# A change to a kernel

A Trainium2 kernel in raw Bass. Each change is traced through the code before it is run; then its result is given, and at the end why.

## The inputs

From the reference program:

~~~python
D_MODEL = 1024
BATCH = 1
SEQ = 256
DEPTH = 1
HEAD_DIM = 64
NSA_HEADS = 8
NSA_GROUPS = 2
NSA_REP = NSA_HEADS // NSA_GROUPS
CMP_BLOCK = 32
CMP_STRIDE = 16
CMP_HIDDEN = 256
SEL_BLOCK = 64
SEL_TOPK = 16
NSA_WINDOW = 512
NSA_QBLOCK = 128
SWA_HEADS = 8
SWA_KV_HEADS = 2
SWA_REP = SWA_HEADS // SWA_KV_HEADS
SWA_WINDOW = 128
SWA_QBLOCK = 128
D_FF = 4 * D_MODEL
NUM_BUCKETS = 32
MAX_DISTANCE = 1024
N_BIAS_HEADS = NSA_HEADS + SWA_HEADS
RMS_EPS = 1e-6
NSA_Q_DIM = NSA_HEADS * HEAD_DIM
NSA_KV_DIM = NSA_GROUPS * HEAD_DIM
SWA_Q_DIM = SWA_HEADS * HEAD_DIM
SWA_KV_DIM = SWA_KV_HEADS * HEAD_DIM
IN_SIZES = (NSA_Q_DIM,) + (NSA_KV_DIM,) * 6 + (3 * NSA_HEADS, SWA_Q_DIM, SWA_KV_DIM, SWA_KV_DIM, D_MODEL, D_MODEL)
IN_DIM = int(sum(IN_SIZES))
IN_OFFSETS = tuple(int(o) for o in np.cumsum(IN_SIZES)[:-1])
EPS = 1e-6
POOL_WINDOWS = (2, 4, 8, 16)
POOL_GROUPS = 4
POOL_WIDTH = D_MODEL // 2
POOL_GROUP_DIM = POOL_WIDTH // POOL_GROUPS
DN_HEADS = 8
CONV_WIDTH = 4
def setup_inputs(seed=0):
    out = dict(first_inputs(seed))
    for name, value in second_inputs(seed + 1).items():
        if name != "x":
            out[name + "_2"] = value
    return out
def setup_inputs(seed=0):
    import zlib
    import numpy as np
    out = dict(_drawn_inputs(seed))
    spreads = {}
    factors = {'attn_sinks': 6.288, 'dn_norm_w_2': 4.043, 'ffn_norm_w_2': 2.957}
    for name, (base, spread) in spreads.items():
        noise = np.random.default_rng([zlib.crc32(name.encode()), seed]).standard_normal(out[name].shape)
        drawn = base * np.exp(spread * noise) if base else spread * noise
        out[name] = jnp.asarray(drawn.astype(out[name].dtype))
    for name, factor in factors.items():
        out[name] = (out[name] * factor).astype(out[name].dtype)
    return out
~~~

## The kernel

This version passes the check below. Parts that the changes do not touch are left out, as marked.

~~~python
import concourse.bass as bass
from concourse import mybir
from contextlib import ExitStack
T = 256
D = 1024
UNITS = 457
class Sem:
    def __init__(self, handle):
        self.handle = handle
        self.value = 0
    def add(self, n):
        self.value += n
        return (self, self.value)
class Lane:
# ... lines 15 to 29 left out
    def do(self, fn, after=(), signal=True):
        self.wait(*after)
        if not signal:
# ... lines 33 to 55 left out
        return self.do(lambda e: e.reciprocal(out, in_), after)
    def memset(self, out, v, *after):
        return self.do(lambda e: e.memset(out, v), after)
    def reduce(self, out, in_, op, *after):
        return self.do(lambda e: e.tensor_reduce(out, in_, mybir.AxisListType.X, op), after)
class Act(Lane):
    def act(self, out, in_, func, *after, **kw):
        return self.do(lambda e: e.activation(out, in_, func, **kw), after)
class Pe(Lane):
    def mm(self, out, lhsT, rhs, start, stop, *after, signal=False):
        return self.do(lambda e: e.matmul(out, lhsT, rhs, start=start, stop=stop, skip_group_check=True),
                       after, signal)
    def tr(self, out, in_, ident, *after, signal=False):
        return self.do(lambda e: e.transpose(out, in_, ident), after, signal)
def program(nc, I, out, tap=None):
    F32 = mybir.dt.float32
    F32R = mybir.dt.float32r
    U32 = mybir.dt.uint32
    ALU = mybir.AluOpType
    AF = mybir.ActivationFunctionType
    RR, RW = 4, 3
    LS = RW - 1
    LD = LS + RR
    ctx = ExitStack()
    with ctx:
        sb = lambda name, shape, dt: ctx.enter_context(nc.sbuf_tensor(name, shape, dt))
        sem = lambda name: Sem(ctx.enter_context(nc.semaphore(name)))
        pe, act, dve, pool, sp = Pe(sem("pe")), Act(sem("act")), Vec(sem("dve")), Vec(sem("pool")), Lane(sem("sp"))
        if tap:
            _state["pool"], _state["lanes"] = pool, (pe, act, dve, pool, sp)
        big = sb("big", [128, 32768], F32)
        XH = sb("xh", [128, 8, T], F32R)
        XL = sb("xl", [128, 8, T], F32R)
        GH = sb("gh", [128, 8, T], F32R)
        GL = sb("gl", [128, 8, T], F32R)
        raw = sb("raw", [128, RR, 1024], F32)
        WH = sb("wh", [128, RW, 1024], F32R)
        WL = sb("wl", [128, RW, 1024], F32R)
        ident = sb("ident", [128, 128], F32)
        ones = sb("ones", [128, 128], F32)
        misc = sb("misc", [128, 1412], F32)
        ET = misc[:, 0:512].rearrange("p (n t) -> p n t", n=2)
        GATE = misc[:, 512:768]
        IOTA = misc[:, 768:896]
        RS2 = misc[:, 896:900]
        RS4 = misc[:, 900:902]
        VG = [misc[:, 900:1028], misc[:, 1028:1156], ones[:, :], ident[:, :]]
        TG = misc[:, 1156:1412]
        cols = sb("cols", [128, I["cols"].shape[1]], F32)
        banks = [ctx.enter_context(nc.psum_tensor(f"bank{i}", [128, 512], F32)) for i in range(8)]
        idle = [[] for _ in range(8)]
        class Arena:
            def __init__(self, at, end):
                self.at, self.end = at, end
            def take(self, n, m=None):
                a = big[:, self.at:self.at + n]
                self.at += n
                assert self.at <= self.end, (self.at, self.end)
                return a if m is None else a.rearrange("p (a b) -> p a b", b=m)
        def take_bank(i):
            free = idle[i]
            assert free is not None, f"bank {i} is in use"
            idle[i] = None
            return banks[i], free
        def quad(x):
            return x[:, :].rearrange("p (a b) -> p a b", b=128)
        def flat(x):
            return x.rearrange("p a b -> p (a b)")
        s_const = sem("const")
        s_ident = sem("ident")
        c_ready = sp.dma(cols[:, :], I["cols"], s_const)
        ones_ready = dve.memset(ones[:, :], 1.0)
        act.act(misc[:, 0:1], ones[:, 0:1], AF.Copy, ones_ready)
        COL = {}
        n = 0
        for name, w in (("mix_pre", 8), ("mix_post", 8), ("mlp_pre", 8), ("mlp_post", 8), ("mix2", 8), ("ffn", 8),
                        ("pool_scale", 4), ("conv", 96), ("dn", 1), ("eps", 1), ("mhalf", 1), ("bd", 8), ("atanh", 10)):
            COL[name] = cols[:, n:n + w]
            n += w
        EPS = COL["eps"]
# ... lines 136 to 144 stand in the diff
                self.ahead = LS
                self.share = 0
                self.early = [sem("early0"), sem("early1")]
                self.load_sem = [sem(f"load{i}") for i in range(RR)]
                self.load, self.hi, self.lo, self.done = {}, {}, {}, {}
            def fetch(self, upto):
                while self.got < min(upto, UNITS) and (self.got < RR or self.got - RR in self.lo):
                    v = self.got
                    self.load[v] = []
                    for w in self.cuts(v):
                        s = self.load_sem[v % RR] if w.stop == 1024 else self.early[v]
                        self.load[v].append(sp.dma(raw[:, v % RR, w], I["wst"][v][:, w], s, self.lo.get(v - RR)))
                    self.got += 1
            def split(self, upto):
                while self.cut < min(upto, UNITS) and (self.cut < RW or self.cut - RW in self.done):
                    v = self.cut
                    w_free = self.done.get(v - RW)
                    self.hi[v], self.lo[v] = [], []
                    for n, w in enumerate(self.cuts(v)):
                        x, h = raw[:, v % RR, w], WH[:, v % RW, w]
                        self.hi[v].append(act.act(h, x, AF.Copy, self.load[v][n], w_free))
                        own = w.stop - w.start - self.share
                        for lane, c in ((dve, slice(0, own)), (pool, slice(own, own + self.share))):
                            if c.start < c.stop:
                                self.lo[v].append(lane.tt(WL[:, v % RW, w][:, c], x[:, c], h[:, c].bitcast(F32),
                                                          ALU.subtract, self.load[v][n], self.hi[v][n], w_free))
                    self.cut += 1
            def cuts(self, v):
                return [slice(0, 512), slice(512, 1024)] if v < 2 else [slice(0, 1024)]
            def take(self):
                v = self.used
                self.used += 1
                self.fetch(v + LD + 1)
                self.split(v + self.ahead + 1)
                self.fetch(v + LD + 1)
                assert v < self.cut
                self.v = v
                return v, WH[:, v % RW, :], WL[:, v % RW, :], self.hi[v], self.lo[v]
        st = Stream()
        sides = []
        soon = []
        pending = []
        turns = [1]
        mains = [[0, 1, 2], 0]
        current = [None]
        place = [0]
        def tick():
            place[0] += 1
            for s in list(sides):
                if next(s, "end") == "end":
                    sides.remove(s)
        def later(n, fn):
            soon.append([n, fn])
        def flush():
            while pending:
                pending.pop(0)()
        def run_soon():
            for job in soon:
                job[0] -= 1
            while soon and soon[0][0] <= 0:
                soon.pop(0)[1]()
        def unit(parts, evac, hooks=None, at=0, hold=False):
            n = place[0] = 0
            if at == 0 and not hold:
                run_soon()
                flush()
            for _ in parts:
                n += 1
                if hooks and n in hooks:
                    hooks[n]()
                if n == at:
                    run_soon()
                    flush()
                if n <= turns[0]:
                    tick()
            for _ in range(n, turns[0]):
                tick()
            if not hold:
                flush()
            pending.append(evac)
# ... lines 225 to 242 left out
        def products(outs, free, x, ready, nk=8, k0=0, first=True, last=True, end=None):
            v, wh, wl, h_ok, l_ok = st.take()
            groups = len(outs)
            for g, o in enumerate(outs):
                for k in range(nk):
# ... lines 248 to 253 left out
                    t = pe.mm(o, b, xh, False, last and k == nk - 1, l_ok, signal=k == nk - 1 and g == groups - 1)
# ... lines 255 to 258 left out
        def two_products(oa, ob, free, x, ready, end):
            two = [(o, st.take()) for o in (oa, ob)]
            for k in range(8):
                xh, xl = x(k)
                c = slice(k * 128, k * 128 + 128)
                for o, (v, wh, wl, h_ok, l_ok) in two:
# ... lines 265 to 268 left out
                    t = pe.mm(o, wl[:, c], xh, False, k == 7, l_ok, signal=k == 7)
# ... lines 270 to 274 left out
        def tile(evac, x, ready, **kw):
            i = main_bank()
            b, free = take_bank(i)
            end = {}
            def ev():
                idle[i] = [evac(b[:, 0:T], end["t"])]
            unit(products([b[:, 0:T]], free, x, ready, end=end), ev, **kw)
        def scaled_by(stat, name):
            def spread():
                tok[name] = stat.into(RSB)
            return {"hooks": {1: stat.sums, 4: spread}, "at": 4}
        def tiles(evacs, x, ready, pair=True, stat=None, name=None):
            kw = scaled_by(stat, name) if stat else {}
            if pair:
                ia, ib = main_bank(), main_bank()
                (ba, fa), (bb, fb) = take_bank(ia), take_bank(ib)
                end = []
                def ev():
                    idle[ia] = [evacs[0](ba[:, 0:T], end[0])]
                    idle[ib] = [evacs[1](bb[:, 0:T], end[1])]
# ... lines 295 to 303 left out
        class Stat:
            def __init__(self, bank, n, *free, lane=None, ring=None, alone=1):
                self.alone, self.own = alone, []
                self.ring = ring or [SQ[:, i, :] for i in range(SQN)]
                self.bank, self.n, self.free, self.c = bank, n, list(free), 0
# ... lines 309 to 325 left out
            def sums(self, scale=None):
                b, free = take_bank(self.bank)
                for tile in range(2):
                    ts = slice(128 * tile, 128 * tile + 128)
                    o = b[:, tile:tile + 1]
                    pe.mm(o, ACC[:, ts], ones[:, 0:1], True, False, free, self.sum, ones_ready)
                    for n, (s, a) in enumerate(self.own):
                        t = pe.mm(o, s[:, ts], ones[:, 0:1], False, n == len(self.own) - 1, a,
                                  signal=n == len(self.own) - 1)
# ... lines 335 to 341 left out
            def spread(self):
                b = banks[self.bank]
                for tile in range(2):
                    t = pe.mm(b[:, T + 128 * tile:T + 128 * tile + 128],
                              RS2[:, 2 + tile:3 + tile].broadcast_to([128, 128]), ident[:, :], True, True, self.t,
                              tok["ident"], signal=True)
                return b[:, T:2 * T], t
            def into(self, dst, *after):
                rs, t = self.spread()
                a = act.act(dst, rs, AF.Copy, t, *after)
                idle[self.bank] = [a]
# ... lines 353 to 358 left out
        SQ = A.take(SQN * T, T)
        TMP = A.take(1024, T)
# ... lines 361 to 366 left out
        def scaled_side(gain, rs_name, name, free, last=None, pace=1):
# ... lines 368 to 372 left out
            for c in range(9):
# ... lines 374 to 381 left out
                for _ in range(pace):
# ... lines 383 to 428 left out
        S = [A.take(512, T) for i in range(NS_)]
# ... lines 430 to 442 left out
        stat = Stat(7, 8, ring=[SQ[:, i, :] for i in range(3)] + [TMP[:, i, :] for i in range(4)])
# ... lines 444 to 455 left out
        for c in range(8):
            stat.add(H[:, c, :], x_ok[c])
        def bias_side():
            VB = flat(QS)[0:16, 0:384]
            b, free = take_bank(6)
            t = pe.mm(b[0:16, 0:384], RELB, ONEH, True, True, free, bias_ok, signal=True)
            t = dve.tt(VB, b[0:16, 0:384], BMASK, ALU.add, t, bias_ok)
            idle[6] = [t]
# ... lines 464 to 497 left out
        def compress_side():
# ... lines 499 to 511 left out
            b, free = take_bank(7)
            for i, (w, x, which, ok) in enumerate(((W1K, CX, "w1k", "xkc"), (W1V, CV, "w1v", "xvc"))):
                for j in range(16):
                    while (which, j // 4) not in tok:
                        yield
                    t = pe.mm(b[0:30, T * i:T * i + T], x[:, j, :], w[:, j, :], j == 0, j == 15, free, tok[ok],
                              tok[which, j // 4], signal=j == 15)
# ... lines 519 to 525 left out
            for i in range(4):
                t = pe.tr(b[:, 32 * i:32 * i + 30], HTM[:, 128 * i:128 * i + 128], ident[0:30, 0:30], t, tok["ident"],
                          signal=i == 3)
# ... lines 529 to 531 left out
            for i in range(2):
                k = pe.mm(b[:, 128:158], W2K[:, i, :], HID[:, i, :], i == 0, i == 1, t, l1_ok, signal=True)
            for i in range(2):
                v = pe.mm(b[0:30, 160:224], HID[:, 2 + i, :], W2V[:, i, :], i == 0, i == 1, signal=True)
# ... lines 536 to 539 left out
            v = pe.mm(b[:, 256:320], SEL, VCS, True, True, v, signal=True)
# ... lines 541 to 544 left out
            idle[7] = [t, tok["kct"]]
        o_ok = [None, None]
        def compressed_side():
# ... lines 548 to 550 left out
            for tile in range(2):
# ... lines 552 to 554 left out
                for g in range(2):
                    bank, free = take_bank(6 + g)
                    r = slice(64 * g, 64 * g + 64)
                    sc = bank[:, 0:64].rearrange("p (a b) -> p a b", b=16)[:, :, 0:15]
                    for c in range(4):
                        t = pe.mm(sc[:, c, :], QN[r, c, ts], KCT[r, 15 * g:15 * g + 15], True, True, free,
                                  tok["kct"], tok[f"qn{c}"], signal=c == 3)
                    masked[g] = dve.tt(SC[:, tile, :, :].rearrange("p (c g) n -> p g c n", g=2)[:, g, :, 0:15], sc,
                                       m[:, :, 0:15].broadcast_to([128, 4, 15]), ALU.add, t)
                    idle[6 + g] = [masked[g]]
# ... lines 565 to 578 left out
            for tile in range(2):
                b, free = take_bank(6 + tile)
                t = pe.tr(b[:, 0:128], SC[:, tile, :, :].rearrange("p a b -> p (a b)"), ident[:, :], t1[tile],
                          pad_ok, tok["ident"], free, signal=True)
                done.append(act.act(PCT[tile], b[:, 0:128], AF.Copy, t, tok["w1"]))
            yield
            for tile in range(2):
                b = banks[6 + tile]
                t = pe.mm(b[:, :], PCT[tile], BDV.rearrange("p a b -> p (a b)"), True, True, done[tile], tok["bdv"],
                          signal=True)
                done[tile] = dve.tt(OA[:, tile, :, :], b[:, :].rearrange("p (a b) -> p a b", b=64),
                                    ST[:, tile, 3, :, None].broadcast_to([128, 8, 64]), ALU.mult, t, sc_ok[tile])
                idle[6 + tile] = [done[tile]]
# ... lines 592 to 601 left out
        def a_scores(s):
            tile, kind, c, g, heads, q, k, v, n, run = geometry(s)
            b, free = take_bank(3 + s % 2)
            r = slice(64 * g, 64 * g + 64)
            for i in range(2):
                cc = c // 2 * 2 + i
                t = pe.mm(b[:, T * i:T * i + n], q[r, cc, 128 * tile:128 * tile + 128], k[r, 0:n], True, True, free,
                          tok[("qn", "qn", "qs")[kind] + str(cc)], tok[("ks", "kw", "kk")[kind]], signal=i == 1)
            exps[s] = t
        def a_bias(s):
            tile, kind, c, g, heads, q, k, v, n, run = geometry(s)
            b = banks[3 + s % 2]
# ... lines 614 to 619 left out
            idle[3 + s % 2] = [t]
# ... lines 621 to 627 left out
        def a_transpose(s):
            tile, kind, c, g, heads, q, k, v, n, run = geometry(s)
            i = (5, 2)[s % 2]
            b, free = take_bank(i)
            for m in range(2 * (tile + 1)):
                t = pe.tr(b[:, 128 * m:128 * m + 128], S[s % NS_][:, m // (tile + 1), 128 * (m % (tile + 1)):
                                                                 128 * (m % (tile + 1)) + 128],
                          ident[:, :], free, exps[s], tok["ident"], signal=m == 2 * tile + 1)
            freed[s] = t
            pts[s] = t
        def a_evac(s):
            tile = steps[s][0]
            i = (5, 2)[s % 2]
            w = 256 * (tile + 1)
            t = act.act(PTS[s % NP_][:, 0:w], banks[i][:, 0:w], AF.Copy, pts[s], pv.get(s - NP_), tok["w1"])
            idle[i] = [t]
            pts[s] = t
        def a_values(s):
            tile, kind, c, g, heads, q, k, v, n, run = geometry(s)
            nb = tile + 1
            i = 6 + run % 2
            free = None
            if c == 0:
                _, free = take_bank(i)
            for m, h in enumerate(heads):
                for j in range(nb):
                    t = pe.mm(banks[i][:, 64 * h:64 * h + 64], PTS[s % NP_][:, (m * nb + j) * 128:(m * nb + j) * 128 + 128],
                              V[:, j, v:v + 64], j == 0, j == nb - 1, free, pts[s], tok["v"],
                              signal=m == 1 and j == nb - 1)
            pv[s] = t
        def a_finish(s):
            tile, kind, c, g, heads, q, k, v, n, run = geometry(s)
            if c < 3:
                return
            i = 6 + run % 2
            r = ST[:, tile, 4 + kind, :]
            if kind == 2:
                e = dve.tt(W8[:, tile, :], NM[:, run, :], NS, ALU.subtract, exps[s])
                e = act.act(W8[:, tile, :], W8[:, tile, :], AF.Exp, e)
                e = dve.tt(SUM[:, run, :], SUM[:, run, :], W8[:, tile, :], ALU.add, e)
                e = dve.recip(r, SUM[:, run, :], e)
            else:
                e = dve.recip(r, SUM[:, run, :], exps[s])
                e = dve.tt(r, r, GS[:, tile, 8 + 8 * kind:16 + 8 * kind], ALU.mult, e, tok["gs"])
            o = banks[i][:, :].rearrange("p (a b) -> p a b", b=64)
            sc = r[:, :, None].broadcast_to([128, 8, 64])
            if kind == 2:
                o_ok[1] = dve.tt(OB[:, tile, :, :], o, sc, ALU.mult, pv[s], e)
                idle[i] = [o_ok[1]]
            else:
                t = dve.tt(TMPO, o, sc, ALU.mult, pv[s], e, o_ok[0])
                idle[i] = [t]
                o_ok[0] = dve.tt(OA[:, tile, :, :], OA[:, tile, :, :], TMPO, ALU.add, t)
                if kind == 0:
                    return
            later(1, lambda: to_features((OA, OB)[kind // 2], 4 * (kind // 2), tile, o_ok[kind // 2], i))
        up_in = {}
        def to_features(src, chunk0, tile, ok, i):
            b, free = take_bank(i)
            for c in range(4):
                t = pe.tr(b[:, 128 * c:128 * c + 128], src[:, tile, 2 * c:2 * c + 2, :].rearrange("p a b -> p (a b)"),
                          ident[:, :], free, ok, signal=c == 3)
            ps = b[:, :].rearrange("p (a b) -> p a b", b=128)
            ts = slice(128 * tile, 128 * tile + 128)
            r = split_into(GH[:, chunk0:chunk0 + 4, ts], GL[:, chunk0:chunk0 + 4, ts], ps, t)
            idle[i] = list(r)
            for c in range(4):
                up_in.setdefault(chunk0 + c, []).extend(r)
        turn_list = []
        s = 0
        while s < len(steps):
            m = 2 if steps[s][0] == 0 else 1
            turn_list.append(list(range(s, s + m)))
            s += m
        stages = [[a_scores], [a_bias], [a_exp], [a_transpose], [a_evac], [a_values], [a_finish]]
        spread = ((4, 5), (2, 3), (1,), (6, 0))
        def attention_side():
            while "qn3" not in tok or "kw" not in tok or "bt" not in tok:
                yield
            n = len(turn_list)
            for turn in range(n + len(stages) - 1):
                while (turn >= 3 and "v" not in tok) or (turn >= 5 and "oc" not in tok) or (turn >= 12 and "qs3" not in tok):
                    yield
                for ks in spread:
                    for k in ks:
                        if 0 <= turn - k < n:
                            for s in turn_list[turn - k]:
# ... lines 715 to 721 stand in the diff
              + [ev_scale(QN[:, c, :], f"qn{c}", "rs1") for c in range(2)], xs, X, stat=stat, name="rs1")
        sides.append(compress_side())
        sides.append(compressed_side())
        for c in range(2, 4):
            tile(ev_scale(QN[:, c, :], f"qn{c}", "rs1"), xs, X)
        sides.append(attention_side())
        st.share = 448
        mains[:] = [[0, 1], 1]
        i0, i1 = 2, 0
        (b0, f0), (b1, f1) = take_bank(i0), take_bank(i1)
        half_rs = dve.ts(HRS, RS2[:, 2:4], 0.5, None, ALU.mult, None, stat.t)
        for u in range(4):
            def parts(u=u):
                v, wh, wl, h_ok, l_ok = st.take()
                for kk in range(2):
                    k = 2 * u + kk
                    w = slice(512 * kk, 512 * kk + 512)
                    for b, f, ts in ((b0, f0, slice(0, 128)), (b1, f1, slice(128, 256))):
                        pe.mm(b[:, :], XH[:, k, ts], wh[:, w], k == 0, False, f if u == 0 else None, h_ok, X[k])
                        pe.mm(b[:, :], XL[:, k, ts], wh[:, w], False, False)
                        t = pe.mm(b[:, :], XH[:, k, ts], wl[:, w], False, k == 7, l_ok, signal=kk == 1)
                        yield
                st.done[v] = tok["tm"] = t
            def ev(u=u):
                if u < 3:
                    return
                r = []
                for tile, (b, i) in enumerate(((b0, i0), (b1, i1))):
                    r += [act.act(V[:, tile, :], b[:, 0:384], AF.Copy, tok["tm"], stat.t, scale=RS2[:, 2 + tile:3 + tile]),
                          act.act(GT[:, tile, :], b[:, 384:408], AF.Tanh, tok["tm"], half_rs,
                                  scale=HRS[:, tile:tile + 1])]
                    idle[i] = r[-2:]
                tok["gs"] = dve.ts(GS, GT, 1.0, 0.5, ALU.add, ALU.mult, r)
                tok["v"] = r
            unit(parts(), ev)
        def ev_gate(dst, name):
            def f(ps, t):
                r = dve.tt(dst, ps, RSB, ALU.mult, t)
                def tanh():
                    tok[name] = act.act(dst, dst, AF.Tanh, r, scale=0.5)
                later(1, tanh)
                return r
            return f
        tile(ev_scale(KK, "kk", "rs1"), xs, X)
        for c in range(4):
            tile(ev_scale(QS[:, c, :], f"qs{c}", "rs1", "vb"), xs, X)
        for c in range(8):
            tile(ev_gate(SA[:, c, :], f"ga{c}"), xs, X)
        for c in range(8):
            tile(ev_gate(SB[:, c, :], f"gb{c}"), xs, X)
        flush()
        tok["x_read"] = st.done[st.v]
        settle()
        while soon:
            run_soon()
        if tap:
            tap("KCT", KCT, tok["kct"])
            tap("OA", OA, o_ok)
            tap("OB", OB, o_ok)
            tap("SA", SA, tok["ga7"])
        st.share = 0
        turns[0] = 1
        mains[:] = [[0, 1, 2], 0]
        Y = QN_QS
        YA, YB_ = flat(TMP[:, 0:2, :]), flat(TMP[:, 2:4, :])
        y_ok = {}
        hold = {}
        def up_pair(i):
            ends = [{}, {}]
            ids = [main_bank(), main_bank()]
            bs = [take_bank(j) for j in ids]
            for n, (gate, chunk0, name) in enumerate(((SA, 0, "ga"), (SB, 4, "gb"))):
                b, free = bs[n]
                def ev(n=n, gate=gate, name=name, b=b):
                    g = flat(gate[:, 2 * i:2 * i + 2, :])
                    a = dve.stt((YA, YB_)[n], g, 1.0, b[:, :], ALU.add, ALU.mult, ends[n]["t"],
                                [tok[name + str(c)] for c in (2 * i, 2 * i + 1)], hold.get("y"))
                    idle[ids[n]] = [a]
                    if n == 0:
                        hold["a"] = a
                        return
                    src = flat(SA[:, 2 * i:2 * i + 2, :])
                    s = dve.tt(src, YA, YB_, ALU.add, a, hold["a"])
                    hold["y"] = s
                    def parts_of_y():
                        h = act.act(flat(XH[:, 2 * i:2 * i + 2, :]), src, AF.Copy, s, tok["x_read"], scale=0.5)
                        l = dve.stt(flat(XL[:, 2 * i:2 * i + 2, :]), src, 0.5,
                                    flat(XH[:, 2 * i:2 * i + 2, :]).bitcast(F32), ALU.mult, ALU.subtract, h,
                                    tok["x_read"])
                        y_ok[2 * i] = y_ok[2 * i + 1] = [h, l]
                    later(1, parts_of_y)
                unit(products([b[:, 0:T], b[:, T:2 * T]], free, gs, up_in, nk=4, k0=chunk0, end=ends[n]), ev)
        for i in range(4):
            up_pair(i)
        g_free = st.done[st.v]
        flush()
        run_soon()
        if tap:
            tap("Y", XH[:, :, :].bitcast(F32), list(y_ok.values()))
        stat = Stat(7, 8)
        def ev_y(c):
            def f(ps, t):
                stat.add(ps, t)
                return act.act(Y[:, c, :], ps, AF.Copy, t)
            return f
        y_end = {}
        def turn(y, gain, gain_next, x_free, soon_=True, scale=None):
            nonlocal stat
            st.ahead = LS
            stat.sums(scale)
            st.split(st.used + RW)
            rs, t = stat.spread()
            old, stat = stat, Stat(6, 8, stat.used, lane=dve)
            m, a, got = {}, {}, {}
            for c in range(9):
                if c < 8:
                    m[c] = dve.stt(y[:, c, :], y[:, c, :], gain[:, c:c + 1], rs, ALU.mult, ALU.mult, t,
                                   y_end.get(c // 2))
                    a[c] = (pool if c else dve).tt(H[:, c, :], H[:, c, :], y[:, c, :], ALU.add, m[c])
                if c:
                    got[c - 1] = unscaled(c - 1, gain_next, a[c - 1], x_free)
            idle[old.bank] = [m[7]]
            def squares():
                for c in range(8):
                    stat.add(H[:, c, :], a[c])
                    yield
                tok["squares"] = True
            if soon_:
                list(squares())
            else:
                sides.append(squares())
            return got, list(a.values())
        tiles([ev_y(c) for c in range(8)], xs, y_ok)
        flush()
        X, h_ok = turn(Y, COL["mix_post"], COL["mlp_pre"], st.done[st.v], soon_=False)
        if tap:
            tap("H1", H, h_ok)
        A = Arena(BASE, 32768)
        QKV = A.take(24 * T, T)
        Q, K, VF = QKV[:, 0:8, :], QKV[:, 8:16, :], QKV[:, 16:24, :]
        SZ = A.take(2048, T)
        GA, GB = A.take(2048, T), A.take(2048, T)
        XA = A.take(1024, T)
        KB = A.take(2048, T)
        DC = A.take(2048, 128)
        LT = A.take(2048, 128)
        TT_AT = A.at
        TT = A.take(2048, 128)
        VB = A.take(2048, 128)
        KD = A.take(1024, 128)
        CT = [A.take(T) for _ in range(3)]
        SM = Arena(A.at, 32768)
        TRI, SUF, NEGM = SM.take(128), SM.take(128), SM.take(128)
        LM = SM.take(384, 128)
        BAW, BAWH, BAWL = SM.take(128), GH[:, 7, 0:128], GL[:, 7, 0:128]
        PW = SM.take(512, 128)
        ALOG, DTB = SM.take(8), SM.take(8)
        B2, G2, E2, U2, V2, NGC, EGC, ESF, RQ, RK, BRK, SS, BE = (SM.take(16, 8) for _ in range(13))
        W2 = SM.take(32, 16)
        INV = SM.take(68, 17)
        R16 = SM.take(64).rearrange("p (g k c) -> p g k c", g=4, k=2)
        T0 = flat(KB).rearrange("p (a b) -> p a b", b=128)
        VN = flat(VF).rearrange("p (a b) -> p a b", b=128)
        BAT = CT[2][0:16, :]
        s_l2 = sem("l2")
        for a, b in ((TRI, I["tri"]), (SUF, I["suf"]), (NEGM, I["negm"]), (LM, I["lmask"]), (BAW, I["baw"]),
                     (ALOG, I["alog"]), (DTB, I["dtb"]), (PW, I["poolw"]), (INV, I["inv"])):
            l2_ok = sp.dma(a, b, s_l2, hold["y"], [t for v in y_ok.values() for t in v])
        hid_ok, hid_free = {}, {}
        HT = [TMP[:, i, :] for i in range(3)]
        ht_free = [None] * 3
        def ev_hidden(n):
            def f(ps, t):
                ht = HT[n % 3]
                e = act.act(ht, ps, AF.Relu, t, ht_free[n % 3], hold.get("y"))
                r = dve.tt(ht, ht, ht, ALU.mult, e)
                later(1, lambda: rest(n, ht, r))
                return e
            return f
        def rest(n, ht, r):
            free = [hid_free.get(n - 8), g_free]
            a = act.act(GH[:, n % 8, :], ht, AF.Copy, r, *free)
            b = dve.tt(GL[:, n % 8, :], ht, GH[:, n % 8, :].bitcast(F32), ALU.subtract, a, *free)
            ht_free[n % 3] = b
            hid_ok[n % 8] = [a, b]
        f_end = [{} for _ in range(4)]
        f_stat = []
        def evac_f(i):
            b = banks[3 + i]
            s = [f_stat[0].add(b[:, T * c:T * c + T], f_end[i]["t"]) for c in range(2)]
            y_end[i] = dve.tt(Y[:, 2 * i:2 * i + 2, :], b[:, :].rearrange("p (a b) -> p a b", b=T),
                              RSA[:, None, :].broadcast_to([128, 2, T]), ALU.mult, s, tok["rs2"])
            idle[3 + i] = [y_end[i]]
        def mlp_out(q):
            for i in range(4):
                b, free = take_bank(3 + i) if q == 0 else (banks[3 + i], None)
# ... lines 918 to 929 left out
        def rs2_side():
            stat.sums()
            yield
            yield
            tok["rs2"] = dve.tt(RSA, RSB, RSB, ALU.mult, stat.into(RSB))
            r = dve.tt(RS4, RS2[:, 2:4], RS2[:, 2:4], ALU.mult, stat.t)
# ... lines 936 to 946 left out
        f_stat.append(Stat(7, 8, stat.used, ht_free, ring=[SQ[:, i, :] for i in range(3)] + [TMP[:, i, :] for i in range(4)],
                           alone=2))
        stat = f_stat[0]
# ... lines 950 to 957 left out
        def side_bank():
            n = 3 + side_at[0] % 4
            side_at[0] += 1
            b, free = take_bank(n)
            return n, b, free
        def quads(lhs, rhs, *after, tr=False):
            n, b, free = side_bank()
            for j in range(4):
                if tr:
                    t = pe.tr(quad(b)[:, j, :], lhs(j), ident[:, :], free, *after, signal=j == 3)
                else:
                    t = pe.mm(quad(b)[:, j, :], lhs(j), rhs(j), True, True, free, *after, signal=j == 3)
# ... lines 970 to 982 left out
        tile(ev_xa(3), xs, X, **scaled_by(stat, "rs3"))
        b7, f7 = take_bank(7)
        def beta_parts():
            for k in range(8):
# ... lines 987 to 989 left out
                tok["ba"] = pe.mm(b7[0:16, 0:T], BAWL[:, w], XH[:, k, :], False, k == 7, signal=k == 7)
# ... lines 991 to 994 left out
        def gates_side():
            t = dve.tt(BAT, b7[0:16, 0:T], RSB[0:16, :], ALU.mult, tok["ba"], tok["rs3"])
            for _ in range(3):
                yield
            for tile in range(2):
                t = pe.tr(b7[:, T + 16 * tile:T + 16 * tile + 16], BAT[:, 128 * tile:128 * tile + 128],
                          ident[0:16, 0:16], t, signal=True)
# ... lines 1002 to 1034 left out
            for _ in range(13):
                yield
            for tile in range(2):
                pe.mm(b7[:, 8 * tile:8 * tile + 8], TRI, G2[:, tile, :], True, True, g)
                d = pe.mm(b7[:, 16 + 8 * tile:24 + 8 * tile], SUF, G2[:, tile, :], True, True, signal=True)
# ... lines 1040 to 1047 left out
            idle[7] = [n, y]
            yield
            for i in range(6):
# ... lines 1051 to 1053 left out
                if 0 < i < 5:
                    n, b, t = tok[f"dm{i - 1}"]
                    t = dve.tt(DC[:, 4 * i - 4:4 * i, :], quad(b), NEGM[:, None, :].broadcast_to([128, 4, 128]), ALU.subtract, t)
                    idle[n] = [t]
# ... lines 1058 to 1097 left out
        def step(n, mm, evac, lag=1):
# ... lines 1099 to 1101 left out
            def second():
                k, b, t = got["x"]
                idle[k] = evac(b, t)
# ... lines 1105 to 1108 left out
        def four_sums(n):
            k, b, free = side_bank()
            for h in range(4):
                for tile in range(2):
                    t = pe.mm(b[:, 4 * tile + h:4 * tile + h + 1], SQ4[:, h, half(tile)], ones[:, 0:1], True, True,
                              free, tok[f"s{(8, 0)[n // 2] + 4 * (n % 2) + h}"], signal=tile == 1)
# ... lines 1115 to 1381 left out
        def pool_side():
            for g in range(4):
# ... lines 1384 to 1398 left out
                for _ in range(8):
                    yield
                i, b, free = side_bank()
                t = pe.mm(b[:, 0:T], PW[:, g, :], x, True, True, free, t, l2_ok, signal=True)
# ... lines 1403 to 1406 left out
                idle[i] = [l]
# ... lines 1408 to 1441 left out
        for i in range(4):
            bi = main_bank()
            b, free = take_bank(bi)
            end = {}
            def ev(i=i, b=b, bi=bi, end=end):
                g = flat(GA[:, 2 * i:2 * i + 2, :])
                a = dve.stt(g, g, 1.0, b[:, :], ALU.add, ALU.mult, end["t"], [tok[f"ga{c}"] for c in range(8)])
                idle[bi] = [a]
# ... lines 1450 to 1483 left out
        stat = Stat(7, 8, og_read, lane=dve)
# ... lines 1485 to 1490 left out
        def mixed_chunk(c):
            X[c] = unscaled(c, COL["ffn"], h_ok[c], og_read)
            stat.add(H[:, c, :], h_ok[c])
# ... lines 1494 to 1504 left out
        XT = [A.take(128) for _ in range(4)]
        CA = [[A.take(256) for _ in range(2)] for _ in range(2)]
# ... lines 1507 to 1520 left out
        def residual_side():
            for tile in range(2):
                for half_ in range(2):
                    b, free = accs[2 * tile + half_]
                    for c in range(4):
                        t = pe.mm(b[:, 128 * c:128 * c + 128], H[:, 4 * half_ + c, 128 * tile:128 * tile + 128],
                                  ident[:, :], c == 0, False, free, list(h_ok.values()), signal=c == 3)
# ... lines 1528 to 1531 left out
        def pair_bank():
            i = pairs[pair_at[0] % len(pairs)]
            pair_at[0] += 1
            b, free = take_bank(i)
            return i, b, free
        def scores(h):
            i, b, free = pair_bank()
            for tile in range(2):
                for k in range(2):
                    t = pe.mm(b[:, 256 * tile + 128 * k:256 * tile + 128 * k + 128],
                              QP[:, 2 * h + k, 128 * tile:128 * tile + 128], KEYS[:, 2 * h + k, :], True, True,
                              free, tok[f"q{2 * h}"], tok[f"q{2 * h + 1}"], l3_ok, signal=tile == 1 and k == 1)
            tok["qp_read"] = t
            def out():
                a = act.act(flat(SC[:, 4 * h:4 * h + 4, :]), b[:, :], AF.Copy, t, mixed)
                idle[i] = [a]
# ... lines 1548 to 1588 left out
        def topk_side():
# ... lines 1590 to 1605 left out
            for _ in range(4):
                yield
            g = act.act(TS, TS, AF.Exp, g)
            for _ in range(8):
# ... lines 1610 to 1614 left out
            for _ in range(4):
                yield
            i, b, free = pair_bank()
            for tile in range(2):
                for n, src in enumerate((FP, FJ)):
                    t = pe.tr(b[:, 256 * n + 128 * tile:256 * n + 128 * tile + 128],
                              src[:, tile, :, :].rearrange("p h k -> p (h k)"), ident[:, :], free,
                              picked, signal=n == 1 and tile == 1)
            for _ in range(3):
                yield
            a = act.act(ET, b[:, :].rearrange("p (n t) -> p n t", n=2), AF.Copy, t)
            idle[i] = [a]
            i, b, free = pair_bank()
            for tile in range(2):
                t = pe.tr(b[:, 128 * tile:128 * tile + 128], TS[:, tile, :, :].rearrange("p h k -> p (h k)"),
                          ident[:, :], free, g, signal=tile == 1)
            for _ in range(3):
                yield
            g = act.act(GATE, b[:, 0:256], AF.Copy, t)
            idle[i] = [g]
# ... lines 1635 to 1638 left out
            for _ in range(8):
# ... lines 1640 to 1653 left out
        tiles([ev_query(u) for u in range(4)], xs, X, stat=stat, name="rs4")
        tile(ev_query(4), xs, X)
        accs += [take_bank(3 + i) for i in range(4)]
# ... lines 1657 to 1672 left out
        def build_side():
# ... lines 1674 to 1686 left out
            def multiply(g):
                i, b, free = pair_bank()
                for j in range(4):
                    vg_free[j] = pe.mm(b[:, 128 * j:128 * j + 128], onehot[g % 4][:, j, 0, :].bitcast(F32), VG[j],
                                       True, True, free, flats[g, j], signal=True)
# ... lines 1692 to 1703 left out
            def fill(g):
                i, b, t, g4, a, n = table[g]
                t0 = 4 * g
                idle[i] = [a]
                assert n == progress[0]
                if n < 128:
                    last["act"] = act.act(ACTS[:, n:128, t0:t0 + 4], g4[:, n:128, :], AF.Copy, t, a, tok["chosen"])
                    idle[i] = [last["act"]]
# ... lines 1712 to 1774 left out
        for n in range(125):
            def up_parts(n=n):
                v, wh, wl, h_ok_, l_ok = st.take()
                s = (n + 4) % 8
                for tile in range(2):
                    a = XH[:, s, 128 * tile:128 * tile + 128]
                    b = XL[:, s, 128 * tile:128 * tile + 128]
                    for half_ in range(2):
                        o, _ = accs[2 * tile + half_]
# ... lines 1784 to 1786 left out
                    for half_ in range(2):
                        o, _ = accs[2 * tile + half_]
                        w = slice(512 * half_, 512 * half_ + 512)
                        t = pe.mm(o[:, :], b, wh[:, w], False, False, signal=half_ == 1)
# ... lines 1791 to 1796 left out
        for tile, half_, n in [(0, 0, 125), (0, 1, 125), (0, 0, 126), (0, 1, 126), (0, 0, 127), (0, 1, 127)] + [
                (1, half_, n) for half_ in range(2) for n in range(125, 128)]:
            v, wh, wl, h_ok_, l_ok = three[n]
            o, _ = accs[2 * tile + half_]
# ... lines 1801 to 1806 left out
            out_ok[tile, half_] = pe.mm(o[:, :], b, wh[:, w], False, n == 127, signal=n == 127)
        for tile in range(2):
            fs = FS[:, 4 * tile:4 * tile + 4]
            (o0, _), (o1, _) = accs[2 * tile:2 * tile + 2]
# ... lines 1811 to 1822 left out
        with nc.Block() as block:
            @block.sync
            def _(e):
                sp.emit(e)
            @block.gpsimd
            def _(e):
                pool.emit(e)
            @block.tensor
            def _(e):
                pe.emit(e)
            @block.scalar
            def _(e):
                act.emit(e)
            @block.vector
            def _(e):
# ... lines 1838 to 1949 left out
~~~

## The check

Each version is built for the chip and then run in the instruction-level simulator with its race detector on. The run must end, and the outputs must be finite and agree with the reference within bounds. A version can fail by a data race, a semaphore race, a deadlock, NaN or inf, wrong values, a read of memory that it has not written, or a refusal by the build. The simulator fills memory that was never written with NaN and refuses most reads of bytes that still belong to an earlier tile.

## Change 1, to the kernel above

~~~diff
--- before.py
+++ after.py
@@ -136,9 +136,11 @@
         MHALF = COL["mhalf"]
         EPS_ = 1e-6
         BD = COL["bd"]
-        def keep_warm(out, n):
-            for _ in range(n):
-                pe.mm(out, ones[:, :], ones[:, :], True, True, ones_ready)
+        def keep_warm(i, n):
+            b, free = take_bank(i)
+            for k in range(n):
+                t = pe.mm(b[:, 0:128], ones[:, :], ones[:, :], True, True, free, ones_ready, signal=k == n - 1)
+            idle[i] = [t]
         class Stream:
             def __init__(self):
                 self.used = self.cut = self.got = 0
@@ -715,7 +717,7 @@
                                 stages[k][0](s)
                     yield
             tok["attn"] = True
-        keep_warm(banks[7][:, 0:128], 10)
+        keep_warm(6, 9)
         turns[0] = 4
         sides.append(bias_side())
         tiles([ev_kc(KC2, "kc"), ev_kc(VC2, "vc"), ev_scale(KS, "ks", "rs1"), ev_scale(KW, "kw", "rs1")]
~~~

### Trace

1. Hunk one rewrites `keep_warm`. It took an output AP and issued `n` unsignalled matmuls. It now takes a bank number, calls `take_bank(i)`, writes `b[:, 0:128]` `n` times, signals only the last matmul and stores its token in `idle[i]`. Hunk two replaces `keep_warm(banks[7][:, 0:128], 10)` by `keep_warm(6, 9)`. The target moves from bank 7 to bank 6, the count from 10 to 9, and the PE semaphore gains one increment.

2. Names and scope. `take_bank`, `idle`, `banks`, `ones` and `ones_ready` are all bound above the definition. `take_bank` returns `banks[i], free` in that order, and the unpack is `b, free`. One call site is printed. Any other call would sit in left-out lines and is not guessed at.

3. Loop by hand with n=9. At k=0 `signal` is False, at k=4 False, and at k=8 it is `8 == 8`, True. So `t` at exit is the token of the ninth matmul; `idle[6] = [t]` therefore holds a real (semaphore, value) pair. `mm` passes `signal` on to `do(..., after, signal)`, whose head is `if not signal:`. Other code, such as `quads`, signals just its last matmul the same way. The earlier eight matmuls are unsignalled.

4. Does one token cover all nine writes? All nine are on the PE queue. The Trainium skill's TensorE page states that matmuls start and complete in program order, so completion of the ninth implies the first eight. Covered.

5. Is bank 6 free at the call? `idle` begins as eight empty lists. The Stat alive here is `Stat(7, 8, ring=...)`, whose constructor only stores the bank; `take_bank(self.bank)` happens in `sums`. The main banks are `[0, 1, 2]`. Nothing printed before the call takes bank 6, though lines 430 to 455 are partly hidden. If a hidden user had released it, `free` would carry its token and the matmuls would wait for it.

6. Who takes bank 6 next? `bias_side` does `take_bank(6)` once sides are ticked. The generator is appended after `keep_warm` returns, so `idle[6]` is `[t]`, not None, and the assert holds. Its matmul to `b[0:16, 0:384]` waits on `free` and `bias_ok`. Could the PE waiting on its own semaphore hang? The increment belongs to an earlier matmul on the same queue, which depends only on `ones_ready` and an earlier `free`, so the value is reached.

7. Stale contents in bank 6: bias uses `True, True`, so start clears the bits and overwrites. The DVE reads exactly `b[0:16, 0:384]`, the written extent, after `t`, and sets `idle[6] = [t]` from the DVE token. `compressed_side` then takes `6 + g` with that token, and its matmuls also start with True. No ones from the warm-up enter a sum.

8. Could the warm-up collide with another engine in bank 6? The first other-engine access is that DVE read, gated by the bias matmul, which completes after the warm-ups in PE order. No overlap in time is possible.

9. Bank 7 loses its warm-up write. Does some read depend on it having been written? `sums` writes `b[:, tile:tile + 1]` starting True, for columns 0 and 1, and the second start clears only bits once the first column's group is over. `spread` writes columns 256 to 511 completely before `into` reads them. In `compress_side` the matmuls write `b[0:30, 0:512]`, then transposes write `b[:, 32*i:32*i+30]`. A whole read of 0:128 would touch columns 30 and 31 of the upper partitions, formerly filled by the warm-up. The reader, lines 529 to 531, is left out; `HID[:, i, :]` feeds a 30-column output `b[:, 128:158]`, which fits a 30-wide read. `compressed_side` slices `[:, :, 0:15]`, so its gaps are not read. No printed line reads an unwritten word.

10. Waits that went away: the old call recorded none in `idle[7]`, so `sums` had no wait from it. Removing those matmuls strips no token. PE values after the new increment are all produced by `add` as the program is built, so later targets shift together.

11. Operands: fp32 `ones` [128,128] on both sides, output 128 fp32 columns in one bank, legal as before. No SBUF is added.

12. Weighing: bookkeeping became stricter, with no cycle and no changed value. The riskiest access is the bias matmul into bank 6 over the warm-up output; it is closed by `idle[i] = [t]` plus PE order and `start=True`. The remaining doubt is the hidden reader in bank 7 and hidden users of bank 6. The forecast is a pass.

Verdict before the run: it passes the check (chance of passing: 90 in 100).

### Result

The version passed the check.

## Why change 1 passed

A near version failed with a data race:

~~~text
PsumBankConflict: PSUM bank conflict (core 0): DVE READ(bank7) and the earlier PE WRITE(bank7) both use PSUM bank 7, partitions 0-31, and nothing orders them: the earlier instruction is PE instruction #1420 and engine DVE is only synchronized with PE instructions through #1410.
Prior Instruction I-3905 :  PE Matmult out=[dt.float32@bank7_set+128:[[512, 128], [1, 128]]] in=[dt.float32@ones_set:[[128, 128], [1, 128]], dt.float32@ones_set:[[128, 128], [1, 128]]] start_tensor_calc=True stop_tensor_calc=True tile_size=(128, 128) tile_position=(0, 0) 
[cut]
~~~

From that version to this one:

~~~diff
--- before.py
+++ after.py
@@ -137,7 +137,9 @@
         EPS_ = 1e-6
         BD = COL["bd"]
-        def keep_warm(out, n):
-            for _ in range(n):
-                pe.mm(out, ones[:, :], ones[:, :], True, True, ones_ready)
+        def keep_warm(i, n):
+            b, free = take_bank(i)
+            for k in range(n):
+                t = pe.mm(b[:, 0:128], ones[:, :], ones[:, :], True, True, free, ones_ready, signal=k == n - 1)
+            idle[i] = [t]
         class Stream:
             def __init__(self):
@@ -716,4 +718,5 @@
                     yield
             tok["attn"] = True
+        keep_warm(6, 9)
         turns[0] = 4
         sides.append(bias_side())
@@ -829,8 +832,6 @@
             st.ahead = LS
             stat.sums(scale)
-            keep_warm(banks[stat.bank][:, T:T + 128], 0)
             st.split(st.used + RW)
             rs, t = stat.spread()
-            keep_warm(banks[stat.bank][:, 128:256], 10)
             old, stat = stat, Stat(6, 8, stat.used, lane=dve)
             m, a, got = {}, {}, {}
~~~

The easiest place to break is the handover of bank 6 from the warm-up matmuls to its next user. `take_bank(i)` marks the bank in use, only the ninth matmul signals, and `idle[i] = [t]` passes that token on. The next printed user, `bias_side`, writes with start True and DVE reads after that matmul's token. The Trainium skill's TensorE page says matmuls complete in program order, so that token covers the warm-ups too.

The near version shows the opposite. In `turn`, `keep_warm(banks[stat.bank][:, 128:256], 10)` came after `stat.spread()` had returned its token. Those ten matmuls were unsignalled and wrote `bank7_set+128`. The message has DVE synchronized through #1410 and the conflicting matmul is #1420, ten later. DVE's read is likely the `dve.stt` on `rs`, which waits on `t` from `spread`; the cut message does not print it.

The columns differ, 128 to 255 against 256 to 511, but the rule, stated by the message and by the skill's PSUM page, is per bank and quadrant.

The old call on bank 7 in the passing kernel was also unsignalled. It was protected because later signalled matmuls in `sums` and `spread` precede the first printed read of that bank in PE order.

The trace in hindsight. Steps 4 and 8 decided it: PE matmuls complete in program order, and the first printed read from another engine waits for a later PE matmul.

Step 9 undercounts with "columns 30 and 31 of the upper partitions". Four transposes of 30 columns at stride 32 leave 30, 31, 62, 63, 94, 95, 126 and 127, eight columns. Its conclusion about printed lines is unaffected.

Steps 5 and 9 left doubts resting on left-out lines, about users of bank 6 and the reader in bank 7. The pass settles both for the simulator. The trace did not compare a warm-up placed before a signalled producer with one placed after it, which is what separates the near version. Chip behaviour: not run.

To carry over. When filler matmuls are added to or moved between PSUM banks, check that they are ordered after other engines' earlier accesses to that bank and quadrant, and that the next access to it by each other engine is ordered after the last filler, for example by a wait on a PE token issued at or after the last filler. Disjoint columns in the same bank and quadrant do not help.
